# A change to a kernel

A Trainium2 kernel in raw Bass. Each change is traced through the code before it is run; then its result is given, and at the end why.

## The inputs

From the reference program:

~~~python
D_MODEL = 1024
BATCH = 1
SEQ = 512
DEPTH = 1
CHUNK = 64
Q_BLOCK = 128
DA_HEADS = 4
DA_HEAD_DIM = 64
DA_WIDTH = DA_HEADS * 2 * DA_HEAD_DIM
SB_HEADS = 8
SB_HEAD_DIM = 64
SB_WIDTH = SB_HEADS * SB_HEAD_DIM
MIX_WIDTH = DA_WIDTH + SB_WIDTH
IN_WIDTH = 3 * DA_WIDTH + 3 * SB_WIDTH
REL_BUCKETS = 32
REL_MAX_DIST = 128
N_GROUPS = 4
EXPERTS_PER_GROUP = 8
N_EXPERTS = N_GROUPS * EXPERTS_PER_GROUP
TOP_K = 2
EXPERT_HIDDEN = 512
MOE_BLOCK = 256
EPS = 1e-6
CTX_LEN = 256
GRID_W = 64
FOURIER_GROUPS = 4
FOURIER_GROUP_DIM = 128
FOURIER_WIDTH = FOURIER_GROUPS * FOURIER_GROUP_DIM
MLA_HEADS = 8
QK_NOPE_DIM = 64
QK_ROPE_DIM = 32
V_HEAD_DIM = 64
Q_LORA_RANK = 256
KV_LORA_RANK = 128
MIX_WIDTH_2 = FOURIER_WIDTH + MLA_HEADS * V_HEAD_DIM
KV_COL = FOURIER_WIDTH + Q_LORA_RANK
IN_WIDTH_2 = FOURIER_WIDTH + Q_LORA_RANK + KV_LORA_RANK + QK_ROPE_DIM
D_FF = -(-8 * D_MODEL // (3 * 256)) * 256
ROPE_BASE = 10000.0
NORM_EPS = 1e-6
_drawn_inputs = setup_inputs
def setup_inputs(seed=0):
    out = dict(first_inputs(seed))
    for name, value in second_inputs(seed + 1).items():
        if name != "x":
            out[name + "_2"] = value
    return out
def setup_inputs(seed=0):
    import zlib
    import numpy as np
    out = dict(_drawn_inputs(seed))
    spreads = {}
    factors = {'qn_g': 2.677,
     'kn_g': 3.153,
     'lam_q1': 62.068,
     'sb_out_g': 2.824,
     'b_router_g': 53.608,
     'b_router_e': 6.544,
     'ctx_2': 3.155,
     'g_q_a_2': 8.0,
     'g_kv_a_2': 2.978,
     'lam_k2': 2.77,
     'subln_g': 4.071,
     'g_ffn': 2.86,
     'b_ada_2': 3.83,
     'g_post_mix_2': 4.877,
     'g_pre_ffn_2': 3.261,
     'g_post_ffn_2': 4.54}
    for name, (base, spread) in spreads.items():
        noise = np.random.default_rng([zlib.crc32(name.encode()), seed]).standard_normal(out[name].shape)
        drawn = base * np.exp(spread * noise) if base else spread * noise
        out[name] = __import__('jax').numpy.asarray(drawn.astype(out[name].dtype))
    for name, factor in factors.items():
        out[name] = (out[name] * factor).astype(out[name].dtype)
    return out
~~~

## The kernel

This version passes the check below. Parts that the changes do not touch are left out, as marked.

~~~python
from contextlib import ExitStack
import numpy as np
import concourse.bass as bass
from concourse import mybir
F32 = mybir.dt.float32
I32 = mybir.dt.int32
ALU = mybir.AluOpType
ACT = mybir.ActivationFunctionType
AX = mybir.AxisListType.X
EPS = 1e-6
NSLOT = 5
SLOT = 4096
CAP = 64
NE = 32
NOVF = 15
NTILE = NE + NOVF
NEG = -1e30
LN_EXP = 6
C_ID, C_BLK, C_ONE, C_NTRI, C_NONE, C_STRI, C_REV, C_IOTA, C_IE, C_THR, C_PERM, C_END = (
    0, 128, 256, 384, 512, 640, 768, 896, 1024, 1056, 1064, 1096)
def flat(x):
    for y in x:
        if y is None:
            continue
        if isinstance(y, list):
            yield from flat(y)
        else:
            yield y
class Queue:
    def __init__(self, sem):
        self.sem, self.n, self.items = sem, 0, []
    def op(self, fn, *after):
        self.n += 1
        self.items.append((fn, list(flat(after)), self.sem, 1))
        return (self.sem, self.n)
    def dma(self, line, fn, *after):
        line.n += 16
        self.items.append((fn, list(flat(after)), line.sem, 16))
        return (line.sem, line.n)
    def raw(self, fn):
        self.items.append((fn, None, None, 0))
    def run(self, eng):
        seen = {}
        for fn, after, sem, by in self.items:
            if after is None:
                fn(eng)
                continue
            for s, v in after:
                if seen.get(s, 0) < v:
                    eng.wait_ge(s, v)
                    seen[s] = v
            fn(eng).then_inc(sem, by)
class Line:
    def __init__(self, sem):
        self.sem, self.n = sem, 0
def program(nc, I, out):
    ctx = ExitStack()
    with ctx:
        body(nc, ctx, I, out)
def body(nc, ctx, I, out):
    def sb(name, shape, dt=F32):
        return ctx.enter_context(nc.sbuf_tensor(name, shape, dt))
    def sem(name):
        return ctx.enter_context(nc.semaphore(name))
    nline = [0]
    def line():
        nline[0] += 1
        return Line(sem(f"d{nline[0]}"))
    def DUMP(name, ap, *after):
        if DBG is None:
            return
        d = nc.dram_tensor("dbg_" + name, tuple(ap.shape), F32, kind="ExternalOutput").ap()
        l_ = line()
        DBG.append(name)
        G.dma(l_, lambda e: e.dma_start(d, ap), *after)
    PE, V, A, G, SP = (Queue(sem(n)) for n in ("pe", "dve", "act", "pool", "sp"))
    ring = sb("ring", [128, NSLOT, SLOT])
    X = sb("X", [128, 4, 1024])
    B1 = sb("B1", [128, 4096])
    B23 = sb("B23", [128, 12288])
    B2, B3 = B23[:, 0:4096], B23[:, 4096:12288]
    TO = sb("TO", [128, 4096])
    TMP = sb("TMP", [128, 4096])
    CST = sb("CST", [128, C_END])
    PRM = sb("PRM", [128, 480])
    LW = sb("LW", [128, 512])
    SMI = sb("SMI", [128, 12], I32)
    ps = ctx.enter_context(nc.psum_tensor("ps", [128, 8, 512], F32))
    psf = ps[:, :, :].rearrange("p b n -> p (b n)")
    P = [ps[:, b, :] for b in range(8)]
    free = [None] * 8
    ydram = nc.dram_tensor("yslots", (NTILE * CAP, 1024), F32, kind="Internal").ap()
    bdram = nc.dram_tensor("biasrow", (4, 640), F32, kind="Internal").ap()
    ident = CST[:, C_ID:C_ID + 128]
    blk = CST[:, C_BLK:C_BLK + 128]
    ones = CST[:, C_ONE:C_ONE + 128]
    ntri = CST[:, C_NTRI:C_NTRI + 128]
    none = CST[:, C_NONE:C_NONE + 128]
    stri = CST[:, C_STRI:C_STRI + 128]
    rev = CST[:, C_REV:C_REV + 128]
    iota = CST[:, C_IOTA:C_IOTA + 128]
    iexp = CST[:, C_IE:C_IE + 32]
    thr = CST[:, C_THR:C_THR + 7]
    perm = CST[64:96, C_PERM:C_PERM + 32]
    at = [0]
    def prm(n):
        at[0] += n
        assert at[0] <= 480
        return PRM[:, at[0] - n:at[0]]
    g_attn, g_ffn, g_pre, g_pref, g_post, g_postf = (prm(8) for _ in range(6))
    qg, kg, sbg, slg, kvg = (prm(1) for _ in range(5))
    qag = prm(2)
    bada = prm(48)
    cc = prm(16).rearrange("p (k r) -> p k r", r=2)
    MOD = prm(96).rearrange("p (k r) -> p k r", r=2)
    Am = prm(16).rearrange("p (k r) -> p k r", r=2)
    Af = prm(8)
    GPm, GPf = prm(8), prm(8)
    ss, rs = prm(4), prm(4)
    sso, rso = prm(16), prm(16)
    nlam = prm(1)
    lt = prm(4)
    mx, nm, zz, rz = (prm(4) for _ in range(4))
    gate = prm(8).rearrange("p (j t) -> p j t", j=2)
    S = prm(8).rearrange("p (j t) -> p j t", j=2)
    small = prm(64)
    epsc = prm(1)
    incl = prm(32)
    slotline = [line() for _ in range(NSLOT + 2)]
    items, arrive, released, where, before = [], [], {}, [], []
    def kview(w, c0, c1):
        return w[:, c0:c1].rearrange("(c p) n -> p c n", p=128)
    def item(*parts):
        items.append(parts)
    def place_items():
        line_up = list(range(NSLOT))
        for i in range(len(items)):
            if i == I_EXP + 5:
                line_up = [NSLOT, NSLOT + 1] + line_up
            if i == I_IN2:
                line_up = [k for k in line_up if k < NSLOT]
            k = line_up.pop(0)
            line_up.append(k)
            before.append(max([j for j in range(i) if where[j] == k], default=None))
            where.append(k)
    def slot_at(i, lo, hi):
        k = where[i]
        return ring[:, k, lo:hi] if k < NSLOT else B3[:, SLOT * (k - NSLOT) + lo:SLOT * (k - NSLOT) + hi]
    def slot(i, n, cols, at=0):
        return slot_at(i, at, at + n * cols).rearrange("p (c n) -> p c n", c=n)
    def issue(i, after):
        ln = slotline[where[i]]
        for off, n, cols, src in items[i]:
            dst = slot(i, n, cols, off)
            t = SP.dma(ln, lambda e, dst=dst, src=src: e.dma_start(dst, src), after)
        arrive.append(t)
    def release(i, tok):
        released[i] = tok
        more()
    def more():
        while len(arrive) < len(items):
            i = len(arrive)
            j = before[i] if before[i] is not None else -where[i]
            if j not in released:
                return
            issue(i, released[j])
    w_in = I["w_in"][0]
    for m in range(6):
        item((0, 8, 512, kview(w_in, 512 * m, 512 * m + 512)))
    I_ADA = len(items)
    for b in range(12):
        item((0, 8, 512, kview(I["w_ada_2"][0], 512 * b, 512 * b + 512)))
    I_WO = len(items)
    for h in range(2):
        item((0, 8, 512, kview(I["w_o"][0], 512 * h, 512 * h + 512)))
    I_EXP = len(items)
    for e in range(NE):
        item((0, 8, 512, kview(I["w1"][0, e], 0, 512)))
        item((0, 8, 512, kview(I["w3"][0, e], 0, 512)))
        item((0, 4, 1024, kview(I["w2"][0, e], 0, 1024)))
    I_IN2 = len(items)
    item((0, 8, 416, kview(I["w_in_2"][0], 512, 928)))
    item((0, 2, 768, kview(I["w_q_b_2"][0], 0, 768)), (1536, 1, 1024, kview(I["w_kv_b_2"][0], 0, 1024)),
         (2560, 4, 128, I["w_fourier_2"][0].rearrange("g c d -> c g d")))
    item((0, 8, 512, kview(I["w_in_2"][0], 0, 512)))
    I_OUT = len(items)
    for h in range(2):
        item((0, 8, 512, kview(I["w_out_2"][0], 512 * h, 512 * h + 512)))
    I_GU = len(items)
# ... lines 190 to 192 left out
    I_DN = len(items)
    for b in range(6):
        n = min(4, 22 - 4 * b)
        item((0, n, 1024, kview(I["w_down_2"][0][512 * b:512 * b + 128 * n, :], 0, 1024)))
    xt = []
    for t in range(4):
        ln = line()
        xt.append(SP.dma(ln, lambda e, t=t: e.dma_start(X[:, t, :], I["x"][0, 128 * t:128 * t + 128, :])))
    place_items()
    for i in range(NSLOT):
        issue(i, None)
    lc = line()
    tcst = A.dma(lc, lambda e: e.dma_start(CST[:, :], I["CST"]))
    OHB = TMP[0:32, 3072:3712]
    RB = LW[0:32, 0:4]
    lb = line()
    A.dma(lb, lambda e: e.dma_start(OHB, I["OHB"]))
    tbias = A.dma(lb, lambda e: e.dma_start(RB, I["rel_bias"]))
    lp = line()
    def col(dst, src):
        return G.dma(lp, lambda e: e.dma_start(dst, src, allow_slow_non_contiguous=True))
    def ccol(dst, name):
        return col(dst, I[name].rearrange("o (c p) -> p (o c)", p=128))
# ... lines 216 to 219 left out
    ccol(slg, "subln_g")
    for j, name in enumerate(("lam_q1", "lam_k1", "lam_q2", "lam_k2")):
        tprm1 = col(LW[:, 64 * j + 64:64 * j + 128], bass.AP(
            tensor=I[name].tensor, offset=0, ap=[[0, 128], [1, 64]]))
    lp = line()
    col(cc[:, :, 0], I["c_2"].rearrange("o (c p) -> p (o c)", p=128))
    col(cc[:, :, 1], I["c_ctx_2"].rearrange("(c p) -> p c", p=128))
# ... lines 227 to 230 left out
    brt = LW[:, 320:356]
    col(brt[:, 0:4], bass.AP(tensor=I["b_router_g"].tensor, offset=0, ap=[[0, 128], [1, 4]]))
    col(brt[:, 4:36], bass.AP(tensor=I["b_router_e"].tensor, offset=0, ap=[[0, 128], [1, 32]]))
    tprm2 = (lp.sem, lp.n)
    ZR = B3[:, 7168:8192]
    tz = V.op(lambda e: e.memset(ZR, 0.0))
    lz = line()
    for r0 in range(NE * CAP, NTILE * CAP, 128):
        n = min(128, NTILE * CAP - r0)
        tzero = A.dma(lz, lambda e, r0=r0, n=n: e.dma_start(ydram[r0:r0 + n, :], ZR[0:n, :]), tz)
    def ln_exp_table():
        A.raw(lambda e: e.add_instruction(mybir.InstLoadActFuncSet(
            name=nc.get_next_instruction_name(), engine=e.engine, act_func_set_id=LN_EXP, ins=[], outs=[])))
    def rstd(dst, src, n, *after):
        t = A.op(lambda e: e.activation(dst, src, ACT.Ln, scale=1.0 / n, bias=epsc[0:src.shape[0], :]), *after, teps)
        return A.op(lambda e: e.activation(dst, dst, ACT.Exp, scale=-0.5), t)
    teps = V.op(lambda e: e.memset(epsc, EPS))
    ln_exp_table()
    def transposes(b, pieces, *after):
        def go(e):
            for o, s in pieces:
                last = e.transpose(o, s, ident[0:s.shape[0], 0:s.shape[0]])
            return last
        return PE.op(go, *after)
    def mms(seq, *after):
        def go(e):
            for o, l, r, st, sp in seq:
                last = e.matmul(o, l, r, start=st, stop=sp, skip_group_check=True)
            return last
        return PE.op(go, *after)
    def acc(o, pairs):
        n = len(pairs)
        return [(o, l, r, k == 0, k == n - 1) for k, (l, r) in enumerate(pairs)]
    nb = [0]
    def bank():
        nb[0] = (nb[0] + 1) % 8
        return nb[0]
    def row_stats(src, junk, after):
        ts = []
        for t in range(4):
            ts.append(A.op(lambda e, t=t: e.activation(junk, src[:, t, :], ACT.Square, accum_out=ss[:, t:t + 1]), after[t], ts))
        return rstd(rs, ss, 1024, ts)
    def rows_to_cols(src, dst, after, scale, bias=None):
        last = []
        for c in range(8):
            b = bank()
            t = transposes(b, [(P[b][:, 128 * k:128 * k + 128], src[:, k, 128 * c:128 * c + 128]) for k in range(4)],
                           after, free[b], tcst)
            if bias is None:
                free[b] = V.op(lambda e, b=b, c=c: e.tensor_scalar(dst[:, c, :], P[b], scale[:, c:c + 1], None, ALU.mult), t)
            else:
                free[b] = V.op(lambda e, b=b, c=c: e.tensor_scalar(dst[:, c, :], P[b], scale[:, c:c + 1],
                                                                   bias[:, c:c + 1], ALU.mult, ALU.add), t)
            last.append(free[b])
        return last
    xn = B1[:, :].rearrange("p (t n) -> p t n", t=4)
    hT = B2.rearrange("p (c n) -> p c n", c=8)
    junk = TMP[:, 0:1024]
    t = row_stats(X, junk, xt)
    tx = [V.op(lambda e, k=k: e.tensor_scalar(xn[:, k, :], X[:, k, :], rs[:, k:k + 1], None, ALU.mult), t) for k in range(4)]
    tqg = V.op(lambda e: e.tensor_scalar(qg, qg, 0.125, None, ALU.mult), tprm1)
    thT = rows_to_cols(xn, hT, [tx, tprm1], g_attn)
    dq, dk, sq, sk = (B3[:, 2048 * m:2048 * m + 2048].rearrange("p (m n) -> p m n", m=4) for m in range(4))
    dv = B1[:, 0:2048].rearrange("p (t n) -> p t n", t=4)
    sv = B1[:, 2048:4096].rearrange("p (t n) -> p t n", t=4)
    ready = {}
    def proj_cols(i, dst, name, norm=None, scale=1.0, after=None):
        w = slot(i, 8, 512)
        done, used = [], []
        for m in range(4):
            b = bank()
            t = mms(acc(P[b], [(w[:, c, 128 * m:128 * m + 128], hT[:, c, :]) for c in range(8)]),
                    thT, arrive[i], free[b])
            used.append(t)
            if norm is None:
                if scale != 1.0:
                    free[b] = A.op(lambda e, b=b, m=m: e.activation(dst[:, m, :], P[b], ACT.Copy, scale=scale), t)
                else:
                    free[b] = V.op(lambda e, b=b, m=m: e.tensor_copy(dst[:, m, :], P[b]), t, after)
                done.append(free[b])
                continue
            done.append(col_norm(dst[:, m, :], P[b], b, 64, blk, norm, t, [tprm1, tqg]))
        release(i, used[-1])
        ready[name] = done
    hold = {}
    def col_norm(dst, src, b, n, ind, gain, after, gready):
        k = nb[0] % 2
        w = src.shape[1]
        sqr = TMP[:, 1024 + 1024 * k:1024 + 1024 * k + w]
        den = TMP[:, 1536 + 1024 * k:1536 + 1024 * k + w]
        t = A.op(lambda e: e.activation(sqr, src, ACT.Square), after, hold.get(k))
        b2 = bank()
        t = mms([(P[b2][:, 0:w], ind, sqr, True, True)], t, free[b2])
        t = A.op(lambda e: e.activation(den, P[b2][:, 0:w], ACT.Ln, scale=1.0 / n, bias=epsc), t, hold.get(k), teps)
        free[b2] = t
        t = A.op(lambda e: e.activation(den, den, ACT.Exp, scale=-0.5), t)
        t = V.op(lambda e: e.scalar_tensor_tensor(out=dst, in0=src, scalar=gain, in1=den, op0=ALU.mult, op1=ALU.mult),
                 t, gready)
        hold[k] = t
# ... lines 330 to 332 left out
    def proj_rows(i, dst, name):
        w = slot(i, 8, 512)
        done = []
        for k in range(4):
            b = bank()
            t = mms(acc(P[b], [(hT[:, c, 128 * k:128 * k + 128], w[:, c, :]) for c in range(8)]),
                    thT, arrive[i], free[b])
            free[b] = A.op(lambda e, b=b, k=k: e.activation(dst[:, k, :], P[b], ACT.Copy), t)
            done.append(free[b])
        release(i, t)
        ready[name] = done
# ... lines 344 to 349 left out
    TB = TO[:, 0:2048].rearrange("p (h n) -> p h n", h=4)
    OD = TO[:, 2048:4096].rearrange("p (t n) -> p t n", t=4)
    TBR = B2[:, 0:2048].rearrange("p (h n) -> p h n", h=4)
# ... lines 353 to 357 left out
    t1 = V.op(lambda e: e.tensor_copy(brs[:, 512:640], P[b1][0:4, 0:128]), t)
    free[b0], free[b1] = t0, t1
# ... lines 360 to 366 left out
        t2 = mms([(P[b], rev, TBR[:, h, :], True, True)], t, free[b], tcst)
        free[b] = V.op(lambda e, h=h, b=b: e.tensor_copy(TB[:, h, :], P[b]), t2)
# ... lines 369 to 373 left out
        tl.append(V.op(lambda e, j=j: e.tensor_tensor_reduce(
            lj, LW[:, 64 + 128 * j:128 + 128 * j], LW[:, 128 + 128 * j:192 + 128 * j], 1.0, 0.0,
            ALU.mult, ALU.add, lt[:, j:j + 1]), tprm1, tl))
# ... lines 377 to 380 left out
    CS = TMP[:, 3712:3968].rearrange("p (k r) -> p k r", r=32)
# ... lines 382 to 385 left out
    t1 = V.op(lambda e: e.memset(CS, 0.0))
    tCS = V.op(lambda e: e.tensor_tensor(CS[:, :, 0:2], cc, ce, ALU.mult), t, t1)
    AD = [B2[:, 2048 + 512 * g:2560 + 512 * g] for g in range(3)]
    tAD = []
    E = [[TMP[:, 1024 * k + 512 * j:1024 * k + 512 * j + 512] for j in range(2)] for k in range(2)]
    WT = [TMP[:, 2048 + 512 * k:2560 + 512 * k] for k in range(2)]
# ... lines 392 to 394 left out
    def da_scores(i):
        qt, h = q_items[i]
        W = 128 * qt + 128
# ... lines 398 to 417 left out
    def da_out(i):
        qt, h = q_items[i]
        W = 128 * qt + 128
# ... lines 421 to 424 left out
        free[4] = A.op(lambda e: e.activation(WT[k][:, 0:W], P[4][:, 0:W], ACT.Copy), t, free_wt[k])
# ... lines 426 to 433 left out
    def ada(b):
        w = slot(I_ADA + b, 8, 512)
        o = 128 * (b % 4)
        seq = [(P[5][32 * j:32 * j + 32, o:o + 128], CS[:, c, :], w[:, c, 128 * j:128 * j + 128], c == 0, c == 7)
               for c in range(8) for j in range(4)]
        t = mms(seq, tCS, arrive[I_ADA + b], free[5] if b % 4 == 0 else None)
        release(I_ADA + b, t)
        if b % 4 == 3:
            free[5] = V.op(lambda e: e.tensor_copy(AD[b // 4], P[5]), t, tTB)
            tAD.append(free[5])
# ... lines 444 to 457 left out
        free[b] = V.op(lambda e, g=g, v=v: e.tensor_tensor(
            MOD[:, 16 * g:16 * g + 16, :], v, bada[:, 16 * g:16 * g + 16].unsqueeze(2).to_broadcast([128, 16, 2]), ALU.add),
            t, tprm2)
        tm.append(free[b])
    t = V.op(lambda e: e.tensor_scalar(Am, MOD[:, 8:16, :], 1.0, None, ALU.add), tm)
    tmod = [V.op(lambda e: e.tensor_tensor(Am, Am, g_pre.unsqueeze(2).to_broadcast([128, 8, 2]), ALU.mult), t)]
# ... lines 464 to 468 left out
    LP = [TMP[:, 1280 * k:1280 * k + 1280] for k in range(2)]
    AE = [TMP[:, 2560:3840], B2[:, 0:1280]]
# ... lines 471 to 476 left out
    def place(i, c):
        b = 3 * (i % 2) + min(c, 2)
        lo = 256 if c == 3 else 0
        return P[b][:, lo:lo + 512 - 128 * c]
# ... lines 481 to 487 left out
        for (lo, hi), b in zip(grp, bs):
# ... lines 489 to 501 left out
        seq = []
# ... lines 503 to 510 left out
        for n, (lo, hi) in enumerate(grp):
# ... lines 512 to 520 left out
    def sb_o(i):
        m, r, k = i // 2, 64 * (i % 2), i % 2
        b = 6 + m % 2
        t = mms([(P[b][r:r + 64, 128 * c:512], sv[:, c, 64 * i:64 * i + 64], AE[k][:, off[c]:off[c] + 512 - 128 * c], c == 0, c == 3)
                 for c in range(4)], adone[i], ready["sv"], free[b] if k == 0 else None)
        free_ae[k] = t
        if k == 1:
            free[b] = V.op(lambda e: e.tensor_copy(oT[:, 4 + m, :], P[b]), t)
            sbout.append(free[b])
# ... lines 530 to 543 left out
        t.append(A.op(lambda e, g=g: e.activation(jk, odv[:, g, :], ACT.Square, accum_out=sso[:, g:g + 1]), odone, free_ae, free_lp, t))
# ... lines 545 to 554 left out
        free[b] = V.op(lambda e, b=b, m=m: e.tensor_scalar(oT[:, m, :], P[b], slg, None, ALU.mult), t, tslg)
# ... lines 556 to 570 left out
    txn = [V.op(lambda e, k=k: e.tensor_scalar(xn[:, k, :], X[:, k, :], rs[:, k:k + 1], None, ALU.mult), t, two) for k in range(4)]
    h2T = B3[:, 0:4096].rearrange("p (c n) -> p c n", c=8)
    WR = B3[:, 4096:4096 + 288].rearrange("p (c n) -> p c n", c=8)
# ... lines 574 to 577 left out
    D = B3[:, 4608:8192]
    dat = [0]
    def tmp(*shape):
        n = int(np.prod(shape))
        v = D[:, dat[0]:dat[0] + n]
        dat[0] += n
        if len(shape) == 2:
            return v.rearrange("p (a b) -> p a b", a=shape[0])
        if len(shape) == 3:
            return v.rearrange("p (a b c) -> p a b c", a=shape[0], b=shape[1])
        return v
    def v(fn, *after):
        return V.op(fn, (V.sem, V.n), *after)
    def tt(o, a, b, op, *after):
        return v(lambda e: e.tensor_tensor(o, a, b, op), *after)
    def ts(o, a, s1, s2, op0, op1=None, *after):
        if op1 is None:
            return v(lambda e: e.tensor_scalar(o, a, s1, None, op0), *after)
        return v(lambda e: e.tensor_scalar(o, a, s1, s2, op0, op1), *after)
    def red(o, a, op):
        return v(lambda e: e.tensor_reduce(o, a, AX, op))
    def bc(a, n):
        return a.unsqueeze(len(a.shape)).to_broadcast(list(a.shape) + [n])
    def mid(a, n):
        return a.unsqueeze(1).to_broadcast([a.shape[0], n, a.shape[1]])
# ... lines 603 to 606 left out
    L = tmp(4, 36)
    free[b] = tt(L, P[b][:, 0:144].rearrange("p (t n) -> p t n", t=4), mid(brt, 4), ALU.add, t, tprm2)
    lg = L[:, :, 0:4]
    def first_max(l, n, m):
        top, eq, oh = tmp(4), tmp(4, n), tmp(4, n)
        red(top, l, ALU.max)
        tt(eq, l, bc(top, n), ALU.is_equal)
        i99 = small[:, 32:32 + n]
        ts(i99, iexp[:, 0:n], -99.0, None, ALU.add)
        tt(eq, eq, mid(i99, 4), ALU.mult)
        ix = tmp(4)
        red(ix, eq, ALU.min)
        tt(oh, mid(i99, 4), bc(ix, n), ALU.is_equal)
        return top, oh
# ... lines 621 to 645 left out
    M = [tmp(4, 32), tmp(4, 32)]
# ... lines 647 to 649 left out
    MS = tmp(4, 32)
    t = tt(MS, M[0], M[1], ALU.add)
    b = br = bank()
    seq = []
# ... lines 654 to 657 left out
    R = tmp(4, 32)
    cnt = tmp(32)
    V.op(lambda e: e.tensor_copy(R, P[br][:, 0:128].rearrange("p (t n) -> p t n", t=4)), t)
    free[b] = v(lambda e: e.tensor_copy(cnt, P[br][:, 128:160]))
# ... lines 662 to 698 left out
    SI = SMI[:, 0:8].rearrange("p (j t) -> p j t", j=2)
# ... lines 700 to 703 left out
    OH = [B2[:, 512 * k:512 * k + 512].rearrange("p (t n) -> p t n", t=4) for k in range(2)]
    OHX = B2[:, 1024:1536].rearrange("p (t n) -> p t n", t=4)
    XT = [B2[:, 1536 + 1024 * k:2560 + 1024 * k].rearrange("p (c n) -> p c n", c=8) for k in range(2)]
    SL = TMP[0:64, 0:512]
    HG = [TMP[0:64, 512 + 512 * k:1024 + 512 * k] for k in range(2)]
    HT = [TMP[:, 1536 + 256 * k:1792 + 256 * k].rearrange("p (f n) -> p f n", f=4) for k in range(2)]
    YS = [TO[:, 512 * k:512 * k + 512] for k in range(2)]
# ... lines 711 to 717 left out
    def onehots(p):
        k = p % 2
        u = []
        for j, dst in ((0, OH[k]), (1, OHX)):
            u.append(V.op(lambda e, j=j, dst=dst: e.scalar_tensor_tensor(
                out=dst, in0=bc(S[:, j, :], 128), scalar=-128.0 * p, in1=mid(iota, 4), op0=ALU.add, op1=ALU.is_equal),
                start, free_oh[k], (V.sem, V.n)))
        return V.op(lambda e: e.tensor_tensor(OH[k], OH[k], OHX, ALU.add), u)
# ... lines 726 to 747 left out
        seq = []
# ... lines 749 to 757 left out
        free[b] = V.op(lambda e: e.tensor_tensor(HG[k], P[b][0:64, :], SL, ALU.mult), u, free_hg[k])
# ... lines 759 to 765 left out
        free[4] = V.op(lambda e: e.tensor_copy(HT[k], P[4][:, 0:256].rearrange("p (f n) -> p f n", f=4)), t, free_ht[k])
        b = 6 + k
        seq = []
# ... lines 769 to 774 left out
        free[b] = A.op(lambda e: e.activation(YS[k], P[b], ACT.Copy), t, free_ys[k], start)
# ... lines 776 to 790 left out
    OX = [TMP[:, 256 * j:256 * j + 256].rearrange("p (t n) -> p t n", t=4) for j in range(2)]
    XX = TMP[:, 512:1024].rearrange("p (c n) -> p c n", c=8)
    SX, HX, YX = TMP[0:64, 1024:1536], TMP[0:64, 1536:2048], TMP[:, 2304:2816]
    TX = TMP[:, 2048:2304].rearrange("p (f n) -> p f n", f=4)
# ... lines 795 to 798 left out
    def passes(step):
        def go(e):
            n = e.alloc_register("passes")
            e.reg_load(n, SMI[0:1, 8:9])
            with e.If_ne(n, 0):
                with e.Fori(0, e.snap(n, min_val=1, max_val=NOVF)):
                    step(e)
        return go
# ... lines 807 to 825 left out
        def step(ins):
            n[0] += 1
            ins.then_inc(lVc, 1)
            e.wait_ge(lVc, n[0])
# ... lines 830 to 873 left out
    def act_pass(e):
        e.wait_ge(goA, 1)
        e.sem_clear(goA)
        e.wait_ge(lP, 2)
        e.activation(SX, P[2][64:128, :], ACT.Silu).then_inc(lA, 1)
        e.wait_ge(lP, 4)
        e.activation(YX, P[6], ACT.Copy).then_inc(lA, 1)
    lVc = sem("loopchain")
    for q, step in ((SP, sp_pass), (V, v_pass), (PE, pe_pass), (A, act_pass)):
# ... lines 883 to 885 left out
    GB = [B3[:, 1024 * k:1024 * k + 1024] for k in range(8)]
    txo = [None] * 4
    gl = [line() for _ in range(8)]
    for k in range(4):
        for j in range(2):
# ... lines 891 to 894 left out
            txo[k] = V.op(lambda e, n=n, k=k, j=j: e.scalar_tensor_tensor(
                out=X[:, k, :], in0=GB[n], scalar=gate[:, j, k:k + 1], in1=X[:, k, :], op0=ALU.mult, op1=ALU.add),
                t, txo[k], txn)
    DUMP("x2", X[:, :, :], txo)
    hcT = TO[:, 0:2048].rearrange("p (c n) -> p c n", c=8)
    ctx_ = TO[:, 2048:4096].rearrange("p (t n) -> p t n", t=2)
    lx = line()
    tcx = SP.dma(lx, lambda e: e.dma_start(ctx_, I["ctx_2"][0].rearrange("(t p) n -> p t n", p=128)), sbout, ydone, toT)
    FT, FC = B3[:, 0:4096].rearrange("p (t n) -> p t n", t=4), B3[:, 4096:4352]
    Vv = B3[:, 4352:7424].rearrange("p (t n) -> p t n", t=6)
    KV = B3[:, 7424:8192]
    lf = line()
    SP.dma(lf, lambda e: e.dma_start(FT, I["FT"].rearrange("(t p) n -> p t n", p=128)), txo)
    tft = SP.dma(lf, lambda e: e.dma_start(FC, I["FC"]))
    jc = TMP[:, 0:1024]
    t = []
    ln_exp_table()
    for k in range(2):
        t.append(A.op(lambda e, k=k: e.activation(jc, ctx_[:, k, :], ACT.Square, accum_out=ss[:, k:k + 1]), tcx, ydone, free_ht, txn, t))
    t = rstd(rs[:, 0:2], ss[:, 0:2], 1024, t)
    t = [V.op(lambda e, k=k: e.tensor_scalar(ctx_[:, k, :], ctx_[:, k, :], rs[:, k:k + 1], None, ALU.mult), t) for k in range(2)]
    thc = []
    for c in range(0, 8, 2):
        b = bank()
        u = transposes(b, [(P[b][:, 256 * d + 128 * k:256 * d + 128 * k + 128], ctx_[:, k, 128 * (c + d):128 * (c + d) + 128])
                           for d in range(2) for k in range(2)], t, free[b])
        for d in range(2):
            free[b] = V.op(lambda e, b=b, c=c, d=d: e.tensor_scalar(
                hcT[:, c + d, :], P[b][:, 256 * d:256 * d + 256], Am[:, c + d, 1:2], MOD[:, c + d, 1:2], ALU.mult, ALU.add), u, tmod)
        thc.append(free[b])
    hT = B1[:, :].rearrange("p (c n) -> p c n", c=8)
    xn2 = B2.rearrange("p (t n) -> p t n", t=4)
    t = row_stats(X, jc, [[txo[k], thc] for k in range(4)])
    txn = [V.op(lambda e, k=k: e.tensor_scalar(xn2[:, k, :], X[:, k, :], rs[:, k:k + 1], None, ALU.mult), t) for k in range(4)]
    thT = rows_to_cols(xn2, hT, [txn, tmod], Am[:, :, 0], MOD[:, 0:8, 0])
    catT = B2.rearrange("p (c n) -> p c n", c=8)
    i1, iw, i0 = I_IN2, I_IN2 + 1, I_IN2 + 2
    W1, W0 = slot(i1, 8, 416), slot(i0, 8, 512)
    WQ = slot(iw, 2, 768)
    WKV = slot_at(iw, 1536, 2560)
    WF = slot(iw, 4, 128, 2560)
    RC = TMP[64:96, 3072:3584]
    RSn = TMP[64:96, 3584:4096]
    lr = line()
    tro = SP.dma(lr, lambda e: e.dma_start(TMP[64:96, 3072:4096], I["ROPE"]), ydone, free_ht)
    hold.clear()
    hold.update({0: [thc], 1: [thc]})
    tkv = []
    b = bank()
    t = mms(acc(P[b][:, 0:256], [(W1[:, c, 256:384], hcT[:, c, :]) for c in range(8)]), thc, arrive[i1], free[b])
    tkv.append(col_norm(KV[:, 0:256], P[b][:, 0:256], b, 128, ones, kvg, t, [tprm2, txo]))
    b = bank()
    t = mms(acc(P[b], [(W1[:, c, 256:384], hT[:, c, :]) for c in range(8)]), thT, free[b])
    tkv.append(col_norm(KV[:, 256:768], P[b], b, 128, ones, kvg, t, tprm2))
    KR = TO[64:96, 2048:2816]
    b, b2 = bank(), bank()
    t = mms(acc(P[b][64:96, 0:256], [(W1[:, c, 384:416], hcT[:, c, :]) for c in range(8)])
            + acc(P[b2][64:96, :], [(W1[:, c, 384:416], hT[:, c, :]) for c in range(8)]), thT, free[b], free[b2])
    free[b] = V.op(lambda e, b=b: e.tensor_copy(KR[:, 0:256], P[b][64:96, 0:256]), t, thc)
    tk = free[b2] = V.op(lambda e, b2=b2: e.tensor_copy(KR[:, 256:768], P[b2][64:96, :]), t)
    tkr = [free[b]]
    def rope(x, after):
        b = bank()
        t = mms([(P[b][64:96, :], perm, x, True, True)], after, free[b])
        s = LW[64:96, 0:512]
        u = V.op(lambda e: e.tensor_tensor(s, P[b][64:96, :], RSn, ALU.mult), t, tro, (V.sem, V.n))
        free[b] = u
        u2 = V.op(lambda e: e.tensor_tensor(x, x, RC, ALU.mult), t, tro)
        return V.op(lambda e: e.tensor_tensor(x, x, s, ALU.add), u, u2)
    tkr.append(rope(KR[:, 256:768], tk))
    qa = TO[:, 0:1024].rearrange("p (m n) -> p m n", m=2)
    bq, tq = [], []
    for m in range(2):
        b = bank()
        bq.append(b)
        tq.append(mms(acc(P[b], [(W1[:, c, 128 * m:128 * m + 128], hT[:, c, :]) for c in range(8)]), thT, free[b]))
    release(i1, tq[-1])
    sq0, sq1, den = TMP[:, 0:512], TMP[:, 512:1024], TMP[:, 1024:1536]
    u = [A.op(lambda e, m=m: e.activation((sq0, sq1)[m], P[bq[m]], ACT.Square), tq[m], thT, tkv) for m in range(2)]
    b = bank()
    t = mms([(P[b], ones, sq0, True, False), (P[b], ones, sq1, False, True)], u, free[b])
    t = free[b] = A.op(lambda e, b=b: e.activation(den, P[b], ACT.Ln, scale=1.0 / 256, bias=epsc), t)
    t = A.op(lambda e: e.activation(den, den, ACT.Exp, scale=-0.5), t)
    tqa = []
    for m in range(2):
        free[bq[m]] = V.op(lambda e, m=m: e.scalar_tensor_tensor(
            out=qa[:, m, :], in0=P[bq[m]], scalar=qag[:, m:m + 1], in1=den, op0=ALU.mult, op1=ALU.mult), t, tkv, tkr, tprm2)
# ... lines 982 to 984 left out
    for k in range(6):
        b = bank()
        t = mms([(P[b].rearrange("p (h n) -> p h n", h=8), KV[:, 128 * k:128 * k + 128], wv, True, True)], tkv, arrive[iw], free[b])
        free[b] = A.op(lambda e, b=b, k=k: e.activation(Vv[:, k, :], P[b], ACT.Copy), t, txo)
        tV.append(free[b])
    tcat = []
    ffree = [tqa]
    UT, AG, FS = TMP[:, 0:512], TMP[:, 512:1536].rearrange("p (t n) -> p t n", t=4), TMP[:, 1536:2048]
    for g in range(4):
        b = bank()
        t = mms(acc(P[b], [(W0[:, c, 128 * g:128 * g + 128], hT[:, c, :]) for c in range(8)]), thT, arrive[i0], free[b])
        tu = free[b] = A.op(lambda e, b=b: e.activation(UT, P[b], ACT.Copy), t, ffree)
        tu0 = t
        ta = []
        for n in range(2):
            b = bank()
            t = mms([(P[b][:, 256 * q:256 * q + 256], UT[:, 128 * (2 * n + q):128 * (2 * n + q) + 128], FC, True, True)
                     for q in range(2)], tu, tft, free[b])
            free[b] = V.op(lambda e, b=b, n=n: e.tensor_copy(AG[:, 2 * n:2 * n + 2, :], P[b].rearrange("p (q n) -> p q n", q=2)), t, ffree)
            ta.append(free[b])
        b = bank()
        t = mms(acc(P[b], [(AG[:, k, 128 * s:128 * s + 128], FT[:, k, 512 * s:512 * s + 512]) for k in range(4) for s in range(2)]),
                ta, tft, free[b])
        tf = free[b] = A.op(lambda e, b=b: e.activation(FS, P[b], ACT.Copy), t, ffree)
        b = bank()
        t = mms([(P[b], WF[:, g, :], FS, True, True)], tf, arrive[iw], free[b])
        free[b] = V.op(lambda e, b=b, g=g: e.tensor_copy(catT[:, g, :], P[b]), t, thT)
        tcat.append(free[b])
        ffree = [t]
    PT = B1[:, 0:3072].rearrange("p (k n) -> p k n", k=6)
    QB = [TO[:, 1024 + 512 * k:1536 + 512 * k] for k in range(2)]
    KB = [TO[:, 2048 + 768 * k:2816 + 768 * k] for k in range(2)]
# ... lines 1017 to 1021 left out
    def head(h):
        k = h % 2
        b = 6
        t = mms(acc(P[b][0:96, :], [(WQ[:, c, 96 * h:96 * h + 96], qa[:, c, :]) for c in range(2)]), tqa, arrive[iw], free[b])
        u0 = A.op(lambda e: e.activation(QB[k][0:96, :], P[6][0:96, :], ACT.Copy), t, free_q[k], tkb)
        free[b] = u0
        b = 7
        t = mms([(P[b][64:96, :], perm, QB[k][64:96, :], True, True)], u0, free[b])
        s = LW[64:96, 0:512]
        u = V.op(lambda e: e.tensor_tensor(s, P[7][64:96, :], RSn, ALU.mult), t, (V.sem, V.n))
        free[b] = u
        u2 = V.op(lambda e: e.tensor_tensor(QB[k][64:96, :], QB[k][64:96, :], RC, ALU.mult), t)
        u = V.op(lambda e: e.tensor_tensor(QB[k][64:96, :], QB[k][64:96, :], s, ALU.add), u, u2)
        tks = []
        for lo, hi, b in ((0, 512, 6), (512, 768, 7)):
            t = mms([(P[b][0:64, 0:hi - lo], WKV[:, 128 * h:128 * h + 64], KV[:, lo:hi], True, True)], free[b])
            free[b] = A.op(lambda e, lo=lo, hi=hi, b=b: e.activation(KB[k][0:64, lo:hi], P[b][0:64, 0:hi - lo], ACT.Copy), t, free_k[k])
            tks.append(free[b])
        hd[h] = [u0, u, tks]
# ... lines 1041 to 1049 left out
            free_q[hk] = free_k[hk] = t
        m1, n1, z1, r1 = (a[:, k:k + 1] for a in (mx, nm, zz, rz))
        u = V.op(lambda e: e.tensor_reduce(m1, o, AX, ALU.max), t)
        u = V.op(lambda e: e.tensor_scalar(n1, m1, -sc, None, ALU.mult), u)
        u = A.op(lambda e: e.activation(E2[k], o, ACT.Exp, bias=n1, scale=sc, accum_out=z1), u, free_e[k], ffree)
        free[2 * k] = free[2 * k + 1] = u
        u = V.op(lambda e: e.reciprocal(r1, z1), u)
        edone[i] = V.op(lambda e: e.tensor_scalar(E2[k], E2[k], r1, None, ALU.mult), u)
    def mla_t(i):
        h, qt, k = i // 4, i % 4, i % 2
        o = psf[:, 2048:2048 + 768]
        t = transposes(4, [(o[:, 128 * c:128 * c + 128], E2[k][:, 128 * c:128 * c + 128]) for c in range(6)],
                       edone[i], free[4], free[5])
        free_e[k] = t
        dst = PT[:, :, 128 * qt:128 * qt + 128]
        free[4] = free[5] = A.op(lambda e: e.activation(dst, o.rearrange("p (c n) -> p c n", c=6), ACT.Copy), t, free_pt)
        if qt == 3:
            r = 64 * (h % 2)
            t = mms([(P[7][r:r + 64, :], Vv[:, c, 64 * h:64 * h + 64], PT[:, c, :], c == 0, c == 5) for c in range(6)],
                    free[4], tV, free[7])
            free_pt[:] = [t]
            free[7] = V.op(lambda e: e.tensor_copy(catT[r:r + 64, 4 + h // 2, :], P[7][r:r + 64, :]), t, thT)
            tcat.append(free[7])
    head(0)
    for i in range(33):
        if i < 32:
            mla_s(i)
        if i % 4 == 1 and i // 4 + 1 < 8:
            head(i // 4 + 1)
        if i >= 1:
            mla_t(i - 1)
    tatt = list(tcat)
    release(iw, tcat and (PE.sem, PE.n))
    release(i0, (PE.sem, PE.n))
    def spread(colv, dst, after):
        res = []
        for n in range(2):
            b = bank()
            dg = TMP[:, 2048:2560].rearrange("p (k n) -> p k n", k=4)
            t = V.op(lambda e, n=n: e.tensor_tensor(dg, mid(ident, 4), bc(colv[:, 4 * n:4 * n + 4], 128), ALU.mult), after, (PE.sem, PE.n))
            t = mms([(P[b], ones, TMP[:, 2048:2560], True, True)], t, free[b])
            free[b] = V.op(lambda e, b=b, n=n: e.tensor_copy(dst[:, 512 * n:512 * n + 512], P[b]), t)
            res.append(free[b])
        return res
    gpm = TO[:, 0:1024]
    gpf = TO[:, 1024:2048]
    tsp = [spread(GPm, gpm, [tmod, tatt]), spread(GPf, gpf, [tmod, tatt])]
    free_yt = []
    def gated(k, b, t, gp):
        y = psf[:, 512 * b:512 * b + 1024]
        u = A.op(lambda e: e.activation(junk, y, ACT.Square, accum_out=ss[:, k:k + 1]), t, tsp)
        u = rstd(rs[:, k:k + 1], ss[:, k:k + 1], 1024, u)
        yt = TMP[:, 1024:2048]
        u = V.op(lambda e: e.scalar_tensor_tensor(out=yt, in0=y, scalar=rs[:, k:k + 1], in1=gp, op0=ALU.mult, op1=ALU.mult), u, free_yt)
        free[b] = free[b + 1] = u
        free_yt[:] = [V.op(lambda e: e.tensor_tensor(X[:, k, :], X[:, k, :], yt, ALU.add), u)]
        return free_yt[0]
    WO = [slot(I_OUT + h, 8, 512) for h in range(2)]
    tx3 = []
    for k in range(4):
        b = 2 * k
        t = mms([x for h in range(2) for x in acc(P[b + h], [(catT[:, c, 128 * k:128 * k + 128], WO[h][:, c, :]) for c in range(8)])],
                tatt, arrive[I_OUT], arrive[I_OUT + 1], free[b], free[b + 1])
        tx3.append(gated(k, b, t, gpm))
    release(I_OUT, t)
    release(I_OUT + 1, t)
    DUMP("cat", catT, tatt)
    DUMP("x3", X[:, :, :], tx3)
    t = row_stats(X, junk, [[tx3[k], tx3] for k in range(4)])
    xn3 = B2.rearrange("p (t n) -> p t n", t=4)
    txn = [V.op(lambda e, k=k: e.tensor_scalar(xn3[:, k, :], X[:, k, :], rs[:, k:k + 1], None, ALU.mult), t, (PE.sem, PE.n)) for k in range(4)]
    thT = rows_to_cols(xn3, hT, [txn, tmod], Af, MOD[:, 24:32, 0])
    aT = B23[:, 0:11264].rearrange("p (f n) -> p f n", f=22)
    SG = [TMP[:, 2048 + 512 * k:2560 + 512 * k] for k in range(2)]
    free_sg = [None, None]
    taT = []
    for b_ in range(11):
        i = I_GU + b_
        wg, wu = slot(i, 8, 256), slot(i, 8, 256, 2048)
        for m in range(2):
            f = 2 * b_ + m
            b, b2 = bank(), bank()
            t1 = mms(acc(P[b], [(wg[:, c, 128 * m:128 * m + 128], hT[:, c, :]) for c in range(8)]), thT, arrive[i], free[b])
            t2 = mms(acc(P[b2], [(wu[:, c, 128 * m:128 * m + 128], hT[:, c, :]) for c in range(8)]), free[b2])
            free[b] = A.op(lambda e, b=b, f=f: e.activation(SG[f % 2], P[b], ACT.Silu), t1, free_sg[f % 2], tsp)
            free[b2] = free_sg[f % 2] = V.op(lambda e, b2=b2, f=f: e.tensor_tensor(aT[:, f, :], P[b2], SG[f % 2], ALU.mult),
                                             t2, free[b], thT)
            taT.append(free[b2])
        release(i, t2)
    fin = []
    for b_ in range(6):
        i = I_DN + b_
        n = min(4, 22 - 4 * b_)
        wd = slot(i, n, 1024)
        for k in range(4):
            seq = []
            for f in range(n):
                ff = 4 * b_ + f
                for h in range(2):
                    seq.append((P[2 * k + h], aT[:, ff, 128 * k:128 * k + 128], wd[:, f, 512 * h:512 * h + 512], ff == 0, ff == 21))
            t = mms(seq, arrive[i], taT, free[2 * k], free[2 * k + 1])
            if b_ == 5:
                u = gated(k, 2 * k, t, gpf)
                lo = line()
                SP.dma(lo, lambda e, k=k: e.dma_start(out[0, 128 * k:128 * k + 128, :], X[:, k, :]), u)
                fin.append((lo.sem, lo.n))
        release(i, t)
    for s, n in fin:
        SP.raw(lambda e, s=s, n=n: e.wait_ge(s, n))
    blk_ = ctx.enter_context(nc.Block())
    blk_.sync(SP.run)
    blk_.gpsimd(G.run)
    blk_.scalar(A.run)
    blk_.vector(V.run)
    blk_.tensor(PE.run)
DBG = None
def constants():
    f = np.float32
    c = np.zeros((128, C_END), f)
    p = np.arange(128)
    c[:, C_ID:C_ID + 128] = np.eye(128)
    c[:, C_BLK:C_BLK + 128] = (p[:, None] // 64 == p[None, :] // 64)
    c[:, C_ONE:C_ONE + 128] = 1
    c[:, C_NTRI:C_NTRI + 128] = -(p[:, None] >= p[None, :]).astype(f)
    c[:, C_NONE:C_NONE + 128] = -1
    c[:, C_STRI:C_STRI + 128] = (p[:, None] < p[None, :])
    c[:, C_REV:C_REV + 128] = np.eye(128)[::-1]
    c[:, C_IOTA:C_IOTA + 128] = p[None, :]
    c[:, C_IE:C_IE + 32] = np.arange(32)[None, :]
    c[:, C_THR:C_THR + 7] = CAP * np.arange(1, 8)[None, :]
    for i in range(32):
        h = (i // 8) % 2
        c[64 + (i + 8 if h == 0 else i - 8), C_PERM + i] = -1 if h == 0 else 1
    rel = np.arange(640) - 511
    n = np.abs(rel)
    nf = np.maximum(n, 1).astype(f)
    large = 8 + (np.log(nf / f(8)) / f(np.log(16.0)) * f(8)).astype(np.int32)
    bucket = np.where(rel > 0, 16, 0) + np.where(n < 8, n, np.minimum(large, 15))
    ohb = (np.arange(32)[:, None] == bucket[None, :]).astype(f)
    a = 2 * np.pi * np.outer(p, p) / 128
    fc = np.concatenate([np.cos(a), np.sin(a)], 1).astype(f)
    q = np.arange(512)
    a = 2 * np.pi * (np.outer(q, q) % 512) / 512
    ft = (np.concatenate([np.cos(a), -np.sin(a)], 1) / 256).astype(f)
    inv = f(10000.0) ** (-np.arange(8, dtype=f) / f(8))
    rope = np.zeros((32, 1024), f)
    for i in range(32):
        pos = (q // 64 if i < 16 else q % 64).astype(f)
        ang = pos * inv[i % 8]
        rope[i, 0:512], rope[i, 512:1024] = np.cos(ang), np.sin(ang)
    return {"CST": c, "OHB": ohb, "FC": fc, "FT": ft, "ROPE": rope}
_INS = ["x", "g_attn", "w_in", "qn_g", "kn_g", "lam_q1", "lam_k1", "lam_q2", "lam_k2", "subln_g", "sb_out_g", "rel_bias",
# ... lines 1202 to 1204 left out
def kernel(**inputs):
    import concourse.bacc as _bacc
    from concourse.bass_utils import run_bass_kernel_spmd as _run
    nc = _bacc.Bacc("TRN2", target_bir_lowering=False, num_devices=1)
    arrays, I = {}, {}
    given = {n: np.ascontiguousarray(inputs[n]) for n in _INS}
    given.update(constants())
    for n, a in given.items():
        arrays[f"in_{n}"] = a
        I[n] = nc.dram_tensor(f"in_{n}", a.shape, mybir.dt.from_np(a.dtype), kind="ExternalInput").ap()
    out = nc.dram_tensor("out_0", (1, 512, 1024), F32, kind="ExternalOutput").ap()
# ... lines 1216 to 1219 left out
~~~

## The check

Each version is built for the chip and then run in the instruction-level simulator with its race detector on. The run must end, and the outputs must be finite and agree with the reference within bounds. A version can fail by a data race, a semaphore race, a deadlock, NaN or inf, wrong values, a read of memory that it has not written, or a refusal by the build. The simulator fills memory that was never written with NaN and refuses most reads of bytes that still belong to an earlier tile. The race detector takes semaphore waits and drains, with what follows from them, as order. Queue order serves between TensorE's matmuls and transposes, except in the row-tile case below; on another engine it does not order a compute instruction's write after an earlier compute instruction's read, whatever the distance. It also counts as data races, when nothing orders them, two engines on one PSUM bank and 32-partition quadrant, reads included; two matmuls from different row tiles of one tiling mode into one bank and quadrant; and two Pool instructions in which different Q7 cores both read or both write the same 16 partitions, the cores being counted from each operand's start partition. A wait on an engine's compute instruction covers its earlier compute instructions. Most reads of SBUF or PSUM bytes last written under another tensor's name are refused, padding included.

## Change 1, to the kernel above

~~~diff
--- before.py
+++ after.py
@@ -3,6 +3,8 @@
 import concourse.bass as bass
 from concourse import mybir
 F32 = mybir.dt.float32
+F32R = mybir.dt.float32r
+SBUF_BYTES = 229376
 I32 = mybir.dt.int32
 ALU = mybir.AluOpType
 ACT = mybir.ActivationFunctionType
@@ -58,8 +60,14 @@
     with ctx:
         body(nc, ctx, I, out)
 def body(nc, ctx, I, out):
+    base, end = {}, [-(-(SBUF_BYTES - nc.sbuf_bytes_remaining) // 32) * 32]
     def sb(name, shape, dt=F32):
-        return ctx.enter_context(nc.sbuf_tensor(name, shape, dt))
+        base[name] = end[0]
+        end[0] += -(-4 * int(np.prod(shape[1:])) // 32) * 32
+        assert end[0] <= SBUF_BYTES
+        return nc.alloc_sbuf_tensor_at(name, shape, dt, offset=base[name])
+    def again(name, shape, on, at=0):
+        return nc.alloc_sbuf_tensor_at(name, shape, F32R, offset=base[on] + 4 * at)
     def sem(name):
         return ctx.enter_context(nc.semaphore(name))
     nline = [0]
@@ -139,6 +147,8 @@
                 line_up = [NSLOT, NSLOT + 1] + line_up
             if i == I_IN2:
                 line_up = [k for k in line_up if k < NSLOT]
+            if i == I_GU:
+                line_up = [k for k in line_up if k < 3]
             k = line_up.pop(0)
             line_up.append(k)
             before.append(max([j for j in range(i) if where[j] == k], default=None))
@@ -1092,7 +1102,7 @@
             res.append(free[b])
         return res
     gpm = TO[:, 0:1024]
-    gpf = TO[:, 1024:2048]
+    gpf = TMP[:, 3072:4096]
     tsp = [spread(GPm, gpm, [tmod, tatt]), spread(GPf, gpf, [tmod, tatt])]
     free_yt = []
     def gated(k, b, t, gp):
@@ -1115,45 +1125,77 @@
     release(I_OUT + 1, t)
     DUMP("cat", catT, tatt)
     DUMP("x3", X[:, :, :], tx3)
+    XH, XL = (again(n, [128, 8, 512], "ring", SLOT * k) for n, k in (("XH", 3), ("XL", 4)))
+    WH = [again(f"WH{k}", [128, 2048], o, 0) for k, o in enumerate(("B1", "TO"))]
+    WL = [again(f"WL{k}", [128, 2048], o, 2048) for k, o in enumerate(("B1", "TO"))]
+    def halves(high, low, src, *after):
+        th = A.op(lambda e: e.activation(high, src, ACT.Copy), *after)
+        return V.op(lambda e: e.tensor_tensor(low, src, high, ALU.subtract), th)
+    def three(o, lh, ll, rh, rl, first, last):
+        return [(o, lh, rh, first, False), (o, lh, rl, False, False), (o, ll, rh, False, last)]
     t = row_stats(X, junk, [[tx3[k], tx3] for k in range(4)])
     xn3 = B2.rearrange("p (t n) -> p t n", t=4)
     txn = [V.op(lambda e, k=k: e.tensor_scalar(xn3[:, k, :], X[:, k, :], rs[:, k:k + 1], None, ALU.mult), t, (PE.sem, PE.n)) for k in range(4)]
-    thT = rows_to_cols(xn3, hT, [txn, tmod], Af, MOD[:, 24:32, 0])
+    HF = [TMP[:, 2048 + 512 * k:2560 + 512 * k] for k in range(2)]
+    free_hf = [tsp, tsp]
+    thT = []
+    for c in range(8):
+        b = bank()
+        t = transposes(b, [(P[b][:, 128 * k:128 * k + 128], xn3[:, k, 128 * c:128 * c + 128]) for k in range(4)], txn, free[b])
+        h = HF[c % 2]
+        free[b] = V.op(lambda e, b=b, c=c, h=h: e.tensor_scalar(h, P[b], Af[:, c:c + 1], MOD[:, 24 + c:25 + c, 0], ALU.mult, ALU.add),
+                       t, tmod, free_hf[c % 2])
+        free_hf[c % 2] = halves(XH[:, c, :], XL[:, c, :], h, free[b])
+        thT.append(free_hf[c % 2])
     aT = B23[:, 0:11264].rearrange("p (f n) -> p f n", f=22)
-    SG = [TMP[:, 2048 + 512 * k:2560 + 512 * k] for k in range(2)]
-    free_sg = [None, None]
-    taT = []
-    for b_ in range(11):
-        i = I_GU + b_
-        wg, wu = slot(i, 8, 256), slot(i, 8, 256, 2048)
-        for m in range(2):
-            f = 2 * b_ + m
-            b, b2 = bank(), bank()
-            t1 = mms(acc(P[b], [(wg[:, c, 128 * m:128 * m + 128], hT[:, c, :]) for c in range(8)]), thT, arrive[i], free[b])
-            t2 = mms(acc(P[b2], [(wu[:, c, 128 * m:128 * m + 128], hT[:, c, :]) for c in range(8)]), free[b2])
-            free[b] = A.op(lambda e, b=b, f=f: e.activation(SG[f % 2], P[b], ACT.Silu), t1, free_sg[f % 2], tsp)
-            free[b2] = free_sg[f % 2] = V.op(lambda e, b2=b2, f=f: e.tensor_tensor(aT[:, f, :], P[b2], SG[f % 2], ALU.mult),
-                                             t2, free[b], thT)
-            taT.append(free[b2])
-        release(i, t2)
+    SG = HF
+    free_sg = [thT, thT]
+    free_w = [tx3, tx3]
+    nw = [0]
+    def split(src, n, *after):
+        k = nw[0] % 2
+        nw[0] += 1
+        hi, lo = (w[k][:, :].rearrange("p (c n) -> p c n", c=n) for w in (WH, WL))
+        return k, hi, lo, halves(hi, lo, src, free_w[k], *after)
+    taT, used = [], {}
+    for f in range(22):
+        i, m = I_GU + f // 2, f % 2
+        k, wh, wl, t = split(slot(i, 16, 256)[:, :, 128 * m:128 * m + 128], 16, arrive[i])
+        if m == 1:
+            release(i, t)
+        b, b2 = bank(), bank()
+        for o, g, bb in ((P[b], 0, b), (P[b2], 8, b2)):
+            seq = [x for c in range(8) for x in three(o, wh[:, g + c, :], wl[:, g + c, :], XH[:, c, :], XL[:, c, :], c == 0, c == 7)]
+            t = mms(seq, thT, t, free[bb])
+            used[bb] = t
+        free_w[k] = t
+        free[b] = A.op(lambda e, b=b, f=f: e.activation(SG[f % 2], P[b], ACT.Silu), used[b], free_sg[f % 2], tsp)
+        free[b2] = free_sg[f % 2] = V.op(lambda e, b2=b2, f=f: e.tensor_tensor(aT[:, f, :], P[b2], SG[f % 2], ALU.mult),
+                                         used[b2], free[b], thT)
+        taT.append(free[b2])
     fin = []
-    for b_ in range(6):
-        i = I_DN + b_
-        n = min(4, 22 - 4 * b_)
-        wd = slot(i, n, 1024)
-        for k in range(4):
-            seq = []
-            for f in range(n):
-                ff = 4 * b_ + f
-                for h in range(2):
-                    seq.append((P[2 * k + h], aT[:, ff, 128 * k:128 * k + 128], wd[:, f, 512 * h:512 * h + 512], ff == 0, ff == 21))
-            t = mms(seq, arrive[i], taT, free[2 * k], free[2 * k + 1])
-            if b_ == 5:
-                u = gated(k, 2 * k, t, gpf)
-                lo = line()
-                SP.dma(lo, lambda e, k=k: e.dma_start(out[0, 128 * k:128 * k + 128, :], X[:, k, :]), u)
-                fin.append((lo.sem, lo.n))
-        release(i, t)
+    xused = [(PE.sem, PE.n)] * 8
+    for g in range(11):
+        i = I_DN + g // 2
+        kw, wh, wl, tw = split(slot(i, 2, 1024, 2048 * (g % 2)), 2, arrive[i])
+        if g % 2 == 1 or g == 10:
+            release(i, tw)
+        for q in range(2):
+            f = 2 * g + q
+            x = f % 8
+            th = halves(XH[:, x, :], XL[:, x, :], aT[:, f, :], taT[f], xused[x])
+            for k in range(4):
+                seq = [y for h in range(2) for y in three(
+                    P[2 * k + h], XH[:, x, 128 * k:128 * k + 128], XL[:, x, 128 * k:128 * k + 128],
+                    wh[:, q, 512 * h:512 * h + 512], wl[:, q, 512 * h:512 * h + 512], f == 0, f == 21)]
+                t = mms(seq, tw, th, free[2 * k] if f == 0 else None, free[2 * k + 1] if f == 0 else None)
+                if f == 21:
+                    u = gated(k, 2 * k, t, gpf)
+                    lo = line()
+                    SP.dma(lo, lambda e, k=k: e.dma_start(out[0, 128 * k:128 * k + 128, :], X[:, k, :]), u)
+                    fin.append((lo.sem, lo.n))
+            xused[x] = t
+        free_w[kw] = t
     for s, n in fin:
         SP.raw(lambda e, s=s, n=n: e.wait_ge(s, n))
     blk_ = ctx.enter_context(nc.Block())
~~~

### Trace

1. Hunks in order.
- Hunk 1: adds `F32R` and `SBUF_BYTES = 229376`.
- Hunk 2: `sb` places tensors at computed byte offsets; `again` makes an F32R tensor over an existing one.
- Hunk 3: from `I_GU` on, ring slots are limited to k < 3.
- Hunk 4: `gpf` moves from TO[1024:2048] to TMP[3072:4096].
- Hunk 5: XH, XL lie over ring slots 3, 4; WH/WL over B1 and TO. The final normalised columns, gate/up and down projections use split F32R operands, three matmuls per product. HF/SG lie at TMP[2048:3072]; banks come from `bank()` and, in the down phase, all 8.

2. Space, since the sum is near the limit. Bytes per partition: ring 81920, X 16384, B1 16384, B23 49152, TO 16384, TMP 16384, CST 4384, PRM 1920, LW 2048, SMI 48 padded to 64. The total is 205024. The limit leaves 24352 for what the builder already took. A 16384-byte carveout plus small constants fits: 205024 + 16384 = 221408. The start comes from `SBUF_BYTES - nc.sbuf_bytes_remaining`, so bytes taken earlier at the low end are skipped. The Trainium skill's SBUF page gives 224 KiB active and 16 KiB of descriptor scratch. It does not say at which end the scratch lies, so placement rests on the builder; the sum itself fits.

3. Do ring slots 3 and 4 still get DMA traffic while XH/XL live there? At `I_IN2` the line-up is a permutation of 0..4. Three IN2 items and two OUT items take each slot once. The line-up is then filtered to 0..2, so all 11 GU and 6 DN items stay there. The last ring readers of 3 and 4 are TensorE matmuls up to the output projection. The first XH write is `halves(XH[:, c, :], ...)` after `free[b]`, a V op behind the transposes, behind `txn`, which waits `(PE.sem, PE.n)` taken after those matmuls. That wait closes it.

4. Can the three-slot rotation starve or deadlock? GU items 0, 1, 2 issue once slots 0..2 are released by IN2/OUT, all released before the loop. GU3 needs GU0, released at f=1 and used at f=6. GU10 needs GU7, released at f=15 and used at f=20. DN0 needs GU8, released at f=17. DN5 follows DN2, released at g=5 and used at g=10. Each release is recorded before the corresponding `arrive[i]` is indexed, and every token's work sits earlier in the queues.

5. Is a released slot still being read? `release(i, t)` at m=1 uses the V token of `halves`. V waits `th` from A, and both engines' m=0 reads lie earlier and are covered. For DN, odd g or g=10 releases the item after both halves; g=10 reads offset 0 of item 5, which holds n=2 chunks.

6. Layout: `slot(i, 16, 256)` spans 4096 words. The old views put gate at 0 and up at 2048, so chunks 0..7 are gate and 8..15 up; `g` is 0 or 8. The column slice gives [128,16,128], matching WH seen as c=16. For DN, [128,2,1024] matches c=2.

7. WH/WL. First writes wait `free_w = [tx3, tx3]`. B1 held hT and PT, read by TensorE before the output projection; TO held qa, QB, KB and `gpm`. Is `gpm` read later? The last four `gated` calls pass `gpf`, and tx3 is the final V add of each earlier `gated`, after its `gpm` read. V's WL write carries no direct `free_w` wait, but `th` does. At f=2, A waits on f=0's last matmul; at g=0, k=0 again and the wait is on f=20's. All words of WH and WL are written under their own names before TensorE reads them.

8. `gpf` in TMP[3072:4096]: who still reads ROPE at partitions 64..95? Head 7's V ops read RC and RSn, and their result feeds the scores. mla_s is left out in part, but `spread` first waits the TensorE count, and `tatt` holds late V tokens from P[7] copies queued after head 7. A wait on an engine's compute instruction covers its earlier compute instructions, so the write is ordered. `yt` is 1024:2048, junk 0:1024 and SG 2048:3072, so nothing overwrites `gpf`. Its read in `gated` follows A's wait on `tsp`.

9. HF: c=0 and c=1 wait `tsp`, after TensorE read `dg`. At c=2, V waits c=0's `halves`, so A's and V's reads are over. SG reuses HF with `free_sg = [thT, thT]`; A's first Silu write is behind every HF read. At f=2 it waits f=0's multiply.

10. Gate/up matmuls. The first group waits `thT`, the split token and `free[b]`. The second waits the first and `free[b2]`, and TensorE has already passed the split wait. Per bank there are 24 matmuls; only c=0's first has start True. Banks return after four f, with `free[b]` set by Silu and `free[b2]` by the multiply. `aT` covers B23[0:11264]; its lowest part held xn3, whose transposes are covered by `thT`.

11. Down phase. `xused` starts at the TensorE count after all gate/up matmuls, so A's first XH overwrite follows their reads. At f=8, x=0 waits f=0's k=3 matmuls. A waits `taT[f]` and V follows A. Start True occurs only at f=0, once per bank, with `free` waits; f=1..20 accumulate while no other engine reads. At f=21, k=0, `gated` reads banks 0 and 1 while TensorE writes 2..7. Does a bank clash arise? No: each k owns 2k and 2k+1.

12. Operand legality and values. TensorE takes two F32R SBUF operands, 512 columns, fp32 PSUM out in one bank. A and V write both halves with F32R outputs; V's two SBUF inputs start at partition 0. hi·hi + hi·lo + lo·hi drops only lo·lo, far below a plain single-rounded product. MOD[:, 24+c:25+c, 0] is [128,1], the same bias column as before.

13. Weighing. No unordered access, stale read or shape fault follows from the printed lines. The riskiest new access is A's write of XH over ring slot 3, closed by `txn` waiting `(PE.sem, PE.n)`; next is the XH reuse in the down phase, closed by `xused`. The residual doubt is the builder's handling of fixed offsets and of F32R operands. The forecast is that it passes.

Verdict before the run: it passes the check (chance of passing: 82 in 100).

### Result

The version passed the check.

## Why change 1 passed

A near version read memory that it had not written, or went out of bounds:

~~~text
RuntimeError: Attempt to read data for sbuf tensor B23 (id: 9) accessed memory that's potentially conflicting with
  - WL0_53 (line 69, 
~~~

From that version to this one:

~~~diff
--- before.py
+++ after.py
@@ -61,9 +61,10 @@
         body(nc, ctx, I, out)
 def body(nc, ctx, I, out):
-    base = {}
+    base, end = {}, [-(-(SBUF_BYTES - nc.sbuf_bytes_remaining) // 32) * 32]
     def sb(name, shape, dt=F32):
-        t = ctx.enter_context(nc.sbuf_tensor(name, shape, dt))
-        base[name] = SBUF_BYTES - nc.sbuf_bytes_remaining - 4 * int(np.prod(shape[1:]))
-        return t
+        base[name] = end[0]
+        end[0] += -(-4 * int(np.prod(shape[1:])) // 32) * 32
+        assert end[0] <= SBUF_BYTES
+        return nc.alloc_sbuf_tensor_at(name, shape, dt, offset=base[name])
     def again(name, shape, on, at=0):
         return nc.alloc_sbuf_tensor_at(name, shape, F32R, offset=base[on] + 4 * at)
~~~

The riskiest place is where the aliases land: XH, XL, WH and WL are fixed-offset tensors at `base[on] + 4 * at`, so each recorded base must equal its host's true address. In `sb` the same `base[name] = end[0]` is both recorded and passed as `offset=base[name]`, so host and alias agree whatever the builder reserved elsewhere.

The near version let `nc.sbuf_tensor` choose the address and inferred it as `SBUF_BYTES - nc.sbuf_bytes_remaining - 4 * int(np.prod(shape[1:]))`. WL0 sits on B1 at word 2048, the last 8192 of B1's 16384 bytes, and B23 is declared next. If B23 follows B1 directly, any base too high pushes WL0's tail into B23, and the message names B23 as read against WL0. Likely the count of remaining bytes leaves out a reservation not below the tensors; its size and place are not printed.

In the passing version such bytes shift hosts and aliases up together; `assert end[0] <= SBUF_BYTES` keeps them inside the 229376 bytes, but does not keep them out of a reservation at the top. The rule, that most reads of bytes last written under another tensor's name are refused, comes from the check and the message. Beyond that, the waits hold: `txn` on `(PE.sem, PE.n)`, `free_w` and `xused`.

The trace in hindsight. Step 2 came nearest: it added the tensors to 205024 bytes, which recounts, and left 24352; it noted that placement "rests on the builder", but did not ask whether alias and host use one address, which `sb` answers by passing the recorded base. Steps 3, 7 and 11 decided the ordering: `txn`, `free_w` with `th`, and `xused` recount correctly. Step 8 rests partly on left-out mla_s, as it says. The pass settles the doubt over fixed offsets and F32R operands for the builder and simulator; a run on the chip is not run.

To carry over. When a change lays one fixed-offset SBUF tensor over another, check that the host is allocated at the very offset recorded for the alias.
